# A change to a kernel

A Trainium2 kernel in raw Bass for eight cores. Each change is traced through the code before it is run; then its result is given, and at the end why.

## The inputs

From the reference program:

~~~python
D_MODEL = 1024
BATCH = 8
SEQ = 2048
DEPTH = 2
N_MIXERS = 2
N_RET_LAYERS = (DEPTH + 1) // 2
N_DSA_LAYERS = DEPTH // 2
RET_HEADS = 4
RET_DK = D_MODEL // RET_HEADS
RET_DV = 2 * RET_DK
RET_CHUNK = 128
RET_IN = 2 * RET_HEADS * RET_DK + 2 * RET_HEADS * RET_DV
ATT_HEADS = 8
ATT_DH = D_MODEL // ATT_HEADS
ATT_KV_HEADS = 2
IDX_HEADS = 8
IDX_DH = 64
TOPK_MAX = 256
Q_BLOCK = 64
DSA_IN = (ATT_HEADS * ATT_DH + 2 * ATT_KV_HEADS * ATT_DH
          + IDX_HEADS * IDX_DH + IDX_DH + IDX_HEADS)
D_FF = 4 * D_MODEL
ROPE_THETA = 10000.0
EPS = 1e-6
def setup_inputs(seed: int = 0) -> dict:
    key = jax.random.key(seed)
    ks = jax.random.split(key, 16)
    nrm = lambda k, shape, scale: jax.random.normal(k, shape, jnp.float32) * scale
    gain = lambda k, shape: 1.0 + 0.02 * jax.random.normal(k, shape, jnp.float32)
    x = jax.random.normal(ks[0], (BATCH, SEQ, D_MODEL), jnp.float32)
    positions = jnp.broadcast_to(jnp.arange(SEQ, dtype=jnp.int32), (BATCH, SEQ))
    return {
        "x": x,
        "positions": positions,
        "attn_norm": gain(ks[1], (DEPTH, D_MODEL)),
        "ret_w_in": nrm(ks[2], (N_RET_LAYERS, D_MODEL, RET_IN), D_MODEL ** -0.5),
        "ret_out_norm": gain(ks[3], (N_RET_LAYERS, RET_HEADS, RET_DV)),
        "ret_w_out": nrm(ks[4], (N_RET_LAYERS, RET_HEADS * RET_DV, D_MODEL), (RET_HEADS * RET_DV) ** -0.5),
        "dsa_w_in": nrm(ks[5], (N_DSA_LAYERS, D_MODEL, DSA_IN), D_MODEL ** -0.5),
        "dsa_q_norm": gain(ks[6], (N_DSA_LAYERS, ATT_DH)),
        "dsa_k_norm": gain(ks[7], (N_DSA_LAYERS, ATT_DH)),
        "dsa_kidx_norm": gain(ks[8], (N_DSA_LAYERS, IDX_DH)),
        "dsa_w_out": nrm(ks[9], (N_DSA_LAYERS, ATT_HEADS * ATT_DH, D_MODEL), (ATT_HEADS * ATT_DH) ** -0.5),
        "mlp_norm": gain(ks[10], (DEPTH, D_MODEL)),
        "mlp_w_up": nrm(ks[11], (DEPTH, D_MODEL, D_FF), D_MODEL ** -0.5),
        "mlp_w_down": nrm(ks[12], (DEPTH, D_FF, D_MODEL), D_FF ** -0.5),
    }
~~~

## The kernel

This version passes the check below. Parts that the changes do not touch are left out, as marked.

~~~python
import math
import numpy as np
import concourse.bass as bass
import concourse.mybir as mybir
from concourse.bass_utils import run_bass_kernel_spmd
F32 = mybir.dt.float32
BF16 = mybir.dt.bfloat16
I32 = mybir.dt.int32
ALU = mybir.AluOpType
AF = mybir.ActivationFunctionType
AX = mybir.AxisListType
NCORES = 8
S = 2048
D = 1024
NT = S // 128
# ... lines 16 to 20 left out
AH, ADH, AG = 8, 128, 2
IH, IDH = 8, 64
# ... lines 23 to 26 left out
TWO_PI = 2 * math.pi
FG = 1024
# ... lines 29 to 31 left out
WSC = IH ** -0.5 * IDH ** -0.5
HT = NT // 2
HS = S // 2
RUNS = [(0, 0), (0, 1), (1, 0), (1, 1)]
# ... lines 36 to 41 stand in the diff
NWO = WO + NBIS + 1
CBC = NWO + NBIS + 1
KB = 1024
BASE = 16512
def cost(u):
    kind = u[0]
    if kind == "ix":
# ... lines 49 to 55 stand in the diff
    total = [sum(cost(u) for u in s) or 1.0 for s in streams]
    total[-1] *= lead
    at, done = [0] * len(streams), [0.0] * len(streams)
    out = []
    while True:
        best = None
        for i, s in enumerate(streams):
            if at[i] < len(s) and (best is None or done[i] * total[best] < done[best] * total[i]):
                best = i
        if best is None:
            return out
        u = streams[best][at[best]]
        out.append(u)
        done[best] += cost(u)
        at[best] += 1
def work_retention():
# ... lines 72 to 87 left out
    out, ready = [("rload",), ("lq", 0), ("lv", 0)], []
# ... lines 89 to 97 left out
        ready = ready[2:]
# ... lines 99 to 120 left out
    u = [("oT", tiles[0])]
# ... lines 122 to 125 left out
    return with_norm(u, 1, {("oM", t, 1): t for t in tiles})
def work_mlp(l, half):
    run = RUNS.index((l, half))
    out = []
    for g in range(NG):
        G = run * NG + g
        for j in range(NJ):
            for tb in range(2):
                out.append(("up", G, j, tb))
                if g == 0 and run:
                    if j < HT // 2:
                        out.append(("xl", run, 2 * j + tb))
                if (j, tb) == (0, 1) and G:
                    out.append(("lm", G, 3))
                if (j, tb) == (4, 1) and G + 1 < 4 * NG:
                    out.append(("lm", G + 1, 0))
        down = []
        for part in range(2):
            for t in range(HT):
                down.append(("dn", G, part, t))
                if (part, t) == (0, 0) and G + 1 < 4 * NG:
                    down.append(("lm", G + 1, 1))
                if (part, t) == (1, 0) and G + 1 < 4 * NG:
                    down.append(("lm", G + 1, 2))
        if l == 0 and g == NG - 1:
            down = [("lg", 2, half)] + with_norm(down, 2, {("dn", G, 1, t): half * HT + t for t in range(HT)})
# ... lines 152 to 172 stand in the diff
    def index(qt):
        return [u for kb in range(qt // 4 + 1) for u in [("ix", qt, kb, hi) for hi in range(IH)] + [("ixf", qt, kb)]]
    def select(qt):
        return [("bp", qt)] + ([("bi", qt, k) for k in range(NBIS)] if qt >= 2 else []) + [("bf", qt)]
    def attend(qt):
        pairs = [(g, kt) for g in range(AG) for kt in range(qt + 1)]
        u = []
        for i in range(len(pairs) + 2):
            if i < len(pairs):
                u.append(("L", qt) + pairs[i])
            if i >= 2:
                g, kt = pairs[i - 2]
                u.append(("P", qt, g, kt))
                if kt == qt:
                    u.append(("ev", qt, g))
        return u
    twos = tiles[0::2]
    score_, search, mask, read = [], [], [], []
    for e in twos:
        first, second = select(e), select(e + 1)
        score_.append(index(e) + index(e + 1))
        search.append([u for i in range(max(len(first), len(second)) - 1)
                       for u in first[:-1][i:i + 1] + second[:-1][i:i + 1]])
        mask.append([first[-1], second[-1]])
        read.append(attend(e) + attend(e + 1))
    n = len(twos)
    read[n - 2].insert(8, ("ld", half))
    read[n - 1] = [("xb", tiles[0]), ("xb", tiles[1])] + read[n - 1]
    out = []
    for i in range(n + 2):
        out += merge(search[i - 1] if 1 <= i <= n else [], score_[i] if i < n else [], read[i - 2] if i >= 2 else [])
        out += mask[i - 1] if 1 <= i <= n else []
    last = [("lg", 3, half), ("xb", tiles[2])]
    for qt in tiles:
        last += [("xb", qt + 3)] if qt + 3 in tiles else []
        last += [("op", qt, 0), ("op", qt, 1)]
    return out + with_norm(last, 3, {("op", t, 1): t for t in tiles})
PHASES = [
# ... lines 211 to 217 stand in the diff
ORDER = [u for phase in PHASES for u in phase]
RING_OF = {"v": "chunk", "g": "chunk", "s": "chunk", "st": "chunk", "o": "chunk", "qk": "qk", "oM": "out", "up": "mlp",
           "dn": "mlp", "dP": "dsa", "ix": "dsa", "L": "dsa", "op": "dsa", "pv": "pv", "on": "on", "nT": "tp",
           "kt": "tp", "oT": "tp", "dT": "tp", "bf": "tp"}
RINGS = [
# ... lines 223 to 225 left out
    {"mlp": [0, 1], "dsa": [2, 3, 4], "pv": [5], "on": [6], "tp": [7]},
    {"mlp": [0, 1], "dsa": [2, 3, 4], "pv": [5], "on": [6], "tp": [7]},
# ... lines 228 to 230 left out
    kind = u[0]
# ... lines 232 to 240 left out
def bank_plan():
    bank, before, last = {}, {}, {}
# ... lines 243 to 253 left out
BANK, BEFORE = bank_plan()
def keys(*kinds):
    return [u for u in ORDER if u[0] in kinds]
class Mark:
    def __init__(self, nc, label, names, step=1):
        self.sem = nc.alloc_semaphore(label)
# ... lines 260 to 262 left out
    def at(self, *name):
        return self.sem, self.value[name[0] if len(name) == 1 else name]
    def up(self):
        return self.sem, self.step
def bc3(ap2d, n):
    return ap2d.unsqueeze(1).to_broadcast([ap2d.shape[0], n, ap2d.shape[1]])
# ... lines 269 to 276 left out
def build():
    nc = bass.Bass("TRN2", target_bir_lowering=False)
    dram = {name: nc.dram_tensor(name, shape, dty, kind="ExternalInput").ap() for name, shape, dty in ALL_INPUTS}
    K = {name: nc.dram_tensor(name, list(arr.shape), BF16 if arr.dtype != np.float32 else F32,
                              kind="ExternalInput").ap() for name, arr in consts().items()}
    out = nc.dram_tensor("out", [S, D], F32, kind="ExternalOutput").ap()
    xs0 = nc.dram_tensor("xs0", [S, D], F32, kind="Internal").ap()
# ... lines 284 to 291 stand in the diff
        return ap[t * 128:(t + 1) * 128, :]
    def sb(name, at, shape, dtype):
        return nc.alloc_sbuf_tensor_at(name, [128] + shape, dtype, offset=BASE + int(at * KB))
    ident = sb("ident", 0, [128], BF16)
    eps = sb("eps", 0.25, [1], F32)
# ... lines 297 to 299 left out
    pst = [sb("pst%d" % i, 0.75 + i * 0.125, [24], F32) for i in range(4)]
# ... lines 301 to 305 left out
    wall = sb("wall", 2.625, [NT, IH], F32)
    gq = sb("gq", 3.125, [ADH], F32)
    gk = sb("gk", 3.625, [ADH], F32)
    gki = sb("gki", 4.125, [IDH], F32)
# ... lines 310 to 352 left out
    ft = {f: sb("ft_" + f, at, [NT, w], F32) for f, w, at in (("sa", 64, 120.5), ("ca", 64, 124.5),
                                                              ("si", 32, 128.5), ("ci", 32, 130.5))}
# ... lines 355 to 361 left out
    kT = sb("kT", 120.5, [AG, S], BF16)
    vtm = sb("vtm", 128.5, [NT, AG * ADH], BF16)
    kiT = sb("kiT", 136.5, [S], BF16)
# ... lines 365 to 373 stand in the diff
    dwo = sb("dwo", 164.5, [AH, D], BF16)
    score = [[sb("score%d%d" % (half, i), (164.5, 172.5, 88.5 + 16 * half, 96.5 + 16 * half)[i], [S], F32)
              for i in range(4)] for half in range(2)]
# ... lines 377 to 382 left out
    pf = [nc.alloc_psum_tensor("pf%d" % i, [128, 512], F32) for i in range(8)]
# ... lines 384 to 389 left out
    def mark(label, names, step=1):
        return Mark(nc, label, names, step)
    def slots(label, n, names):
        names = list(names)
        return [Mark(nc, "%s%d" % (label, i), names[i::n], 16) for i in range(n)]
# ... lines 395 to 397 left out
    cin = mark("cin", ["all"], 16 * 9)
# ... lines 399 to 403 left out
    nhb = mark("nhb", norms)
    fills = [f for u in ORDER for f in fillings(u) if RING_OF[f[0]] == "tp"]
    tpd = mark("tpd", fills)
    tev = mark("tev", fills)
    setup = mark("setup", ["eps", "mhalf", "ones", "tau0"])
    gqin = mark("gqin", ["all"], 16)
    gq_s = mark("gq_s", ["scaled"])
# ... lines 411 to 438 left out
    xrst = slots("xrst", 2, range(HT, NT))
# ... lines 440 to 447 left out
    dn_p = mark("dn_p", [u[1:] for u in keys("dn")])
    dn_a = mark("dn_a", [u[1:] for u in keys("dn")])
    xin = [mark("xin%d" % i, range(1, 4), 64) for i in range(2)]
    xst = [mark("xst%d" % i, range(4), 64) for i in range(2)]
# ... lines 452 to 459 stand in the diff
    dp_at = {u: i for i, u in enumerate(dps)}
# ... lines 461 to 473 stand in the diff
    ix_s = mark("ix_s", [u for u in index if HEADS[u[2]] != "AP"])
    ix_c = mark("ix_c", [u for u in index if HEADS[u[2]] == "AP"])
    heads = {role: [u for u in index if HEADS[u[2]] == role] for role in HEADS}
# ... lines 477 to 497 left out
    l_e = mark("l_e", pairs)
# ... lines 499 to 502 left out
    ev_d = mark("ev_d", groups)
    op_p = mark("op_p", [u[1:] for u in keys("op")])
    op_a = mark("op_a", [u[1:] for u in keys("op")])
# ... lines 506 to 512 stand in the diff
        if i == 3:
            return xb[t % 4][:]
        if i == 1 and t >= HT:
            return xr[t % 2][:]
# ... lines 517 to 530 stand in the diff
    def index_keys(qt, kb):
        return kb * 512, min((qt + 1) * 128, (kb + 1) * 512)
    def sync_program(sp):
        for u in ORDER:
            kind = u[0]
            if kind == "rload":
                sp.dma_start(out=posi[:], in_=dram["positions"].partition_broadcast(128)).then_inc(posin.sem, 16)
                sp.dma_start(out=inv[:], in_=K["inv128"]).then_inc(posin.sem, 16)
                sp.dma_start(out=gain[0][:], in_=dram["attn_norm"][0].partition_broadcast(128)).then_inc(gin[0].sem, 16)
                sp.dma_start(out=ident[:], in_=K["ident"]).then_inc(cin.sem, 16)
                sp.dma_start(out=kdv[:], in_=K["kdv"]).then_inc(cin.sem, 16)
                sp.dma_start(out=epsq[:], in_=K["epsq"]).then_inc(cin.sem, 16)
                sp.dma_start(out=maskT[:], in_=K["maskT"]).then_inc(cin.sem, 16)
                sp.dma_start(out=gain_o[:], in_=dram["ret_out_norm"][0].rearrange("h d -> (h d)").partition_broadcast(
                    128)).then_inc(cin.sem, 16)
# ... lines 546 to 565 left out
            elif kind == "oT":
# ... lines 567 to 573 left out
                else:
                    if t >= HT + 2:
                        sp.wait_ge(*nhb.at(1, t - 2))
                        sp.wait_ge(*xrst[t % 2].at(t - 2))
                    sp.dma_start(out=xr[t % 2][:], in_=rows(dram["x"], t)).then_inc(*xain[t % 2].up())
            elif kind == "oM" and u[1] >= HT and u[2] == 1:
                t = u[1]
                sp.wait_ge(*om_a.at(t, 1))
                sp.dma_start(out=rows(xs0, t), in_=xr[t % 2][:]).then_inc(*xrst[t % 2].up())
            elif kind == "dtl":
                sp.wait_ge(*om_p.at(NT - 1, 1))
                with nc.allow_non_contiguous_dma(reason="positions by tile"):
                    sp.dma_start(out=dposi[:], in_=dram["positions"].rearrange("(t p) -> p t", p=128)).then_inc(
                        dtin.sem, 16)
# ... lines 588 to 596 stand in the diff
                    if half:
                        sp.wait_ge(*tpd.at("bf", HT - 1, 0))
                    sp.dma_start(out=gain[2][:], in_=dram["attn_norm"][1].partition_broadcast(128)).then_inc(
                        gin[2].sem, 16)
                else:
                    sp.wait_ge(*l_p.at(half * HT + HT - 1, 1, half * HT + HT - 1))
                    sp.dma_start(out=gain[3][:], in_=dram["mlp_norm"][1].partition_broadcast(128)).then_inc(
                        gin[3].sem, 16)
            elif kind == "xl":
                _, run, tl = u
                l, half = RUNS[run]
                if tl % 4 == 0:
                    sp.wait_ge(*xst[tl // 4].at(run - 1))
                    if run < 3:
                        sp.wait_ge(*nhb.at(2, RUNS[run - 1][1] * HT + tl + 3))
                t = half * HT + tl
                if l == 0:
                    sp.wait_ge(*xrst[t % 2].at(t))
                else:
                    sp.wait_ge(*xbst[t % 4].at(t))
                sp.dma_start(out=xacc[:, tl, :], in_=rows((xs0, xs2)[l], t)).then_inc(xin[tl // 4].sem, 16)
            elif kind == "dn" and u[1] % NG == NG - 1 and u[2] == 1:
                _, G, _, tl = u
                l, half = RUNS[G // NG]
                sp.wait_ge(*dn_a.at(G, 1, tl))
                sp.dma_start(out=rows((xs1, out)[l], half * HT + tl), in_=xacc[:, tl, :]).then_inc(xst[tl // 4].sem, 16)
            elif kind == "tl":
# ... lines 624 to 635 stand in the diff
                if qt % HT == 0:
                    sp.wait_ge(*ix_p.at(last, last // 4, IH - 1))
                    sp.wait_ge(*xst[0].at(half))
                elif qt % HT == 2:
                    sp.wait_ge(*ev_d.at(last, 1))
# ... lines 641 to 643 left out
                if qt >= 4:
                    sp.wait_ge(*xbst[qt % 4].at(qt - 4))
                    sp.wait_ge(*nhb.at(3, qt - 4))
                sp.dma_start(out=xb[qt % 4][:], in_=rows(xs1, qt)).then_inc(*xbin[qt % 4].up())
            elif kind == "op" and u[2] == 1:
                qt = u[1]
                sp.wait_ge(*op_a.at(qt, 1))
                sp.dma_start(out=rows(xs2, qt), in_=xb[qt % 4][:]).then_inc(*xbst[qt % 4].up())
        for i in range(2):
            sp.wait_ge(*xst[i].at(3))
    def tensor_program(pe):
        def fresh(f):
            if BEFORE[f] is not None:
# ... lines 657 to 662 stand in the diff
            return pf[BANK[f]][:].bitcast(BF16) if RING_OF[f[0]] == "tp" else pf[BANK[f]]
        def block_ready(i, t0):
            pe.wait_ge(tev.sem, max(tev.value["nT", i, t] for t in range(t0, t0 + 4)))
        for u in ORDER:
            kind = u[0]
            if kind == "nT":
                _, i, t = u
                if (i, t) == (0, 0):
                    pe.wait_ge(*cin.at("all"))
                pe.wait_ge(*nhb.at(i, t))
                to, of = fresh(u), hb[i][slot(i, t)]
                for k in range(KT):
                    ins = pe.transpose(out=to[:, k * 128:(k + 1) * 128], in_=of[:, k * 128:(k + 1) * 128],
                                       identity=ident[:])
                ins.then_inc(*tpd.up())
            elif kind == "qk":
                _, h, w, tb, dti = u
# ... lines 680 to 682 left out
                bank = fresh(u)
                wt = (wq, wk)[w][h % 2]
                for k in range(KT):
                    ins = pe.matmul(out=bank[:], lhsT=wt[:, k, dti * 128:(dti + 1) * 128],
                                    rhs=hT0[:, k, tb * 512:(tb + 1) * 512], start=(k == 0), stop=(k == KT - 1))
                ins.then_inc(*qk_p.up())
            elif kind == "kt":
                _, h, c4 = u
                pe.wait_ge(*ro_a.at(h, 1, c4, 1))
                to = fresh(u)
                for ci in range(4):
                    for dti in range(2):
                        c = c4 * 4 + ci
                        ins = pe.transpose(out=to[:, ci * 256 + dti * 128:ci * 256 + (dti + 1) * 128],
# ... lines 697 to 760 left out
            elif kind == "up":
                _, G, j, tb = u
# ... lines 763 to 767 left out
                bank = fresh(u)
                for k in range(KT):
                    ins = pe.matmul(out=bank[:], lhsT=wup[j // 4][:, k, j % 4 * 128:(j % 4 + 1) * 128],
# ... lines 771 to 773 left out
            elif kind == "dn":
                _, G, part, tl = u
# ... lines 776 to 779 left out
                bank = fresh(u)
                for j in range(NJ):
                    ins = pe.matmul(out=bank[:], lhsT=uT[:, j, tl * 128:(tl + 1) * 128], rhs=wdn[part][:, j, :],
                                    start=(j == 0), stop=(j == NJ - 1))
                ins.then_inc(*dn_p.up())
            elif kind == "dP":
                half, c, t = u[1:]
                c0, c1 = CH[c][:2]
                if t == half * HT:
                    pe.wait_ge(*winin[WIN_AT[c]].at(half, c))
                if c == CH_ORDER[0]:
                    pe.wait_ge(*tev.at("nT", 2, t))
                bank = fresh(u)
                wt = win[WIN_AT[c]]
                for k in range(KT):
                    ins = pe.matmul(out=bank[:, 0:c1 - c0], lhsT=hTh[1][half][:, k, t % HT * 128:(t % HT + 1) * 128],
                                    rhs=wt[:, k, 0:c1 - c0], start=(k == 0), stop=(k == KT - 1))
# ... lines 797 to 805 stand in the diff
                                       in_=qkr[dp_at[u[1:]] % 2][:, i * 128:(i + 1) * 128], identity=ident[:])
                ins.then_inc(*tpd.up())
            elif kind == "ix":
# ... lines 809 to 811 left out
                if (qt % HT, kb, hi) == (0, 0, 0):
                    pe.wait_ge(tev.sem, max(tev.value[f] for f in fills if f[0] == "dT" and f[1] == qt // HT))
                pe.matmul(out=fresh(u)[:, 0:k1 - k0], lhsT=qiT[po:po + 64, hi // 2, qt % HT * 128:(qt % HT + 1) * 128],
                          rhs=kiT[po:po + 64, k0:k1], start=True, stop=True).then_inc(*ix_p.up())
            elif kind == "bf":
                qt = u[1]
                pe.wait_ge(*b_d.at(qt, "mask"))
                for k8 in range(0, qt + 1, 8):
                    to = fresh(u + (k8,))
                    for j in range(min(8, qt + 1 - k8)):
                        ins = pe.transpose(out=to[:, j * 128:(j + 1) * 128],
                                           in_=nmask[qt % 2][:, (k8 + j) * 128:(k8 + j + 1) * 128], identity=ident[:])
                    ins.then_inc(*tpd.up())
            elif kind == "L":
                _, qt, g, kt = u
                pe.wait_ge(*tev.at("bf", qt, kt // 8 * 8))
                bank = fresh(u)
# ... lines 829 to 832 left out
            elif kind == "P":
# ... lines 834 to 836 left out
                if kt == 0:
                    pv, on = fresh(("pv", qt, g)), fresh(("on", qt, g))
# ... lines 839 to 852 left out
    def scalar_program(act):
        ups = {u[1:]: i for i, u in enumerate(keys("up"))}
        up_list = [u[1:] for u in keys("up")]
        for u in ORDER:
# ... lines 857 to 917 left out
            elif kind == "st" and u[2] > 0:
# ... lines 919 to 922 left out
                for dti in range(2):
                    act.wait_ge(*kv_a.at(h, c - 1, dti))
                    ins = act.activation(out=Sbf[c % 2][:, dti, :], in_=Tst[:, dti, :], func=AF.Copy, scale=cd)
# ... lines 926 to 936 left out
            elif kind == "oT":
                t = u[1]
                for half in range(2):
                    act.wait_ge(*tpd.at("oT", t, half))
                    if t >= 2:
                        act.wait_ge(*om_p.at(t - 2, 1))
                    act.copy(out=ogT[t % 2][:, half * 8:(half + 1) * 8, :],
                             in_=pb(u + (half,)).rearrange("p (k n) -> p k n", k=8)).then_inc(*tev.up())
            elif kind == "up":
# ... lines 946 to 949 left out
                act.activation(out=rl[n % 2][:], in_=pf[BANK[u]][:], func=AF.Relu).then_inc(*up_r.up())
            elif kind == "dt" and u[2] == 7:
                f = u[1]
# ... lines 953 to 1000 stand in the diff
                elif c == 2:
                    act.copy(out=kT[:, :, t * 128:(t + 1) * 128],
                             in_=pb(u)[:, 0:256].rearrange("p (g s) -> p g s", g=AG)).then_inc(*tev.up())
                elif c == 3:
                    act.copy(out=qiT[:, :, tl * 128:(tl + 1) * 128],
                             in_=pb(u)[:, 0:512].rearrange("p (a s) -> p a s", a=4)).then_inc(*tev.up())
                else:
                    act.copy(out=kiT[:, t * 128:(t + 1) * 128], in_=pb(u)[:, 0:128]).then_inc(*tev.up())
            elif kind == "ix" and HEADS[u[3]][0] == "A":
                _, qt, kb, hi = u
                k0, k1 = index_keys(qt, kb)
                bank = pf[BANK[u]]
                act.wait_ge(*ix_p.at(*u[1:]))
                if HEADS[hi] == "AD":
                    act.activation(out=bank[:, 0:k1 - k0], in_=bank[:, 0:k1 - k0], func=AF.Relu).then_inc(*ix_r.up())
# ... lines 1016 to 1021 left out
            elif kind == "bi" and u[1] % 2:
# ... lines 1023 to 1032 left out
                act.activation(out=nmask[1][:, 0:nkeys], in_=score[qt // HT][qt % 4][:, 0:nkeys], func=AF.Sign,
                               bias=bs[:, cur:cur + 1], scale=1.0, accum_out=bs[:, 4:5]).then_inc(*b_a.up())
                act.wait_ge(*b_a.at(qt, k, 0))
                act.activation(out=bs[:, 5:6], in_=bs[:, 4:5], func=AF.Sign, bias=bs[:, CBC:CBC + 1],
                               scale=1.0).then_inc(*b_a.up())
# ... lines 1038 to 1064 left out
    def vector_program(dve):
# ... lines 1066 to 1084 left out
        for u in ORDER:
# ... lines 1086 to 1155 left out
            elif kind == "oM":
                _, t, half = u
                sl = slice(half * 512, (half + 1) * 512)
                to = xacc[:, t, sl] if t < HT else xr[t % 2][:, sl]
# ... lines 1160 to 1162 left out
            elif kind == "dn":
                _, G, part, tl = u
# ... lines 1165 to 1175 left out
            elif kind == "dt":
# ... lines 1177 to 1179 left out
                if i == 0:
                    dve.wait_ge(*dtab.at("posf"))
                    if f != "sa":
                        dve.wait_ge(*dtrig.at({"ca": "sa", "si": "ca", "ci": "si"}[f]))
                    dve.tensor_tensor(out=a0, in0=bc_last(dposf[:], w), in1=bc3((inva if w == 64 else invi)[:], NT),
                                      op=ALU.mult).then_inc(*dtab.up())
                elif i == 1:
                    dve.wait_ge(*dtab.at(f, 0))
                    dve.tensor_scalar(out=a0, in0=a0, scalar1=math.pi / 2 if f[0] == "c" else 0.0, scalar2=None,
# ... lines 1189 to 1219 stand in the diff
                n, bank, w = block_at[qt, kb], pf[BANK[u]], wall[:, qt, hi:hi + 1]
                sc = score[qt // HT][qt % 4][:, k0:k1]
                if HEADS[hi] == "AD":
                    dve.wait_ge(*ix_r.at(*u[1:]))
                    dve.wait_ge(*ix_s.at(qt, kb, {1: 0, 3: 1, 5: 3, 7: 5}[hi]))
                    dve.scalar_tensor_tensor(out=sc, in0=bank[:, 0:k1 - k0], scalar=w, in1=sc, op0=ALU.mult,
                                             op1=ALU.add).then_inc(*ix_s.up())
                else:
                    dve.wait_ge(*ix_p.at(*u[1:]))
                    to = sc
                    if HEADS[hi] == "DP":
                        to = irl[2][:, 0:k1 - k0]
# ... lines 1232 to 1240 left out
            elif kind == "bp":
                qt = u[1]
                bs, sc = bst[qt % 2], score[qt // HT][qt % 4]
# ... lines 1244 to 1320 left out
    def gpsimd_program(pool):
# ... lines 1322 to 1327 left out
        for u in ORDER:
# ... lines 1329 to 1380 left out
            elif kind == "lm":
                _, G, part = u
                l, g = RUNS[G // NG][0], G % NG
                if part < 2:
                    if G:
                        pool.wait_ge(*up_p.at(G - 1, 4 * part + 3, 1))
                    c0 = g * FG + part * FG // 2
                    pool.dma_start(out=wup[part][:], in_=dram["mlp_w_up"][l][:, c0:c0 + FG // 2].rearrange(
                        "(k p) f -> p k f", p=128)).then_inc(*wupin[part].up())
                else:
                    if G:
                        pool.wait_ge(*dn_p.at(G - 1, part - 2, HT - 1))
                    c0 = (part - 2) * 512
# ... lines 1394 to 1396 left out
            elif kind == "up":
                _, G, j, tb = u
# ... lines 1399 to 1405 left out
            elif kind == "wl":
                _, half, c = u
                if c < 2:
                    pool.wait_ge(*dp_p.at(half, (3, 2)[c], half * HT + HT - 1))
                elif half == 0:
                    pool.wait_ge(*nhb.at(1, NT - 1))
                    pool.wait_ge(*xrst[0].at(NT - 2))
                    pool.wait_ge(*xrst[1].at(NT - 1))
                elif c == 4:
                    pool.wait_ge(*xbst[3].at(HT - 1))
                else:
                    pool.wait_ge(*op_p.at(HT - 1, 1))
                c0, c1 = CH[c][:2]
                pool.dma_start(out=win[WIN_AT[c]][:], in_=dsa_w_in[:, c0:c1].rearrange(
                    "(k p) f -> p k f", p=128)).then_inc(*winin[WIN_AT[c]].up())
            elif kind == "ld":
# ... lines 1422 to 1450 stand in the diff
                r = [irl[i][:, 0:k1 - k0] for i in range(3)]
                pool.wait_ge(*(ix_c if HEADS[hi] == "AP" else ix_s).at(*u[1:]))
                if HEADS[hi] == "AP":
                    i = 0 if hi == 2 else 1
                    pool.tensor_scalar(out=r[i], in0=r[i], scalar1=wall[:, qt, hi:hi + 1], scalar2=1.0, op0=ALU.mult,
                                       op1=ALU.mult).then_inc(*ix_w.up())
                    if i:
                        pool.wait_ge(*ix_w.at(*u[1:]))
                        pool.tensor_tensor(out=r[0], in0=r[0], in1=r[1], op=ALU.add).then_inc(*ix_a.up())
                else:
                    pool.wait_ge(*ix_a.at(qt, kb, 0))
                    pool.tensor_tensor(out=r[0], in0=r[0], in1=r[2], op=ALU.add).then_inc(*ix_a.up())
            elif kind == "ixf":
                _, qt, kb = u
                k0, k1 = index_keys(qt, kb)
                sc = score[qt // HT][qt % 4][:, k0:k1]
# ... lines 1467 to 1519 left out
~~~

## The check

Each version is built for the chip and then run in the instruction-level simulator with its race detector on. The run must end, and the outputs must be finite and agree with the reference within bounds. A version can fail by a data race, a semaphore race, a deadlock, NaN or inf, wrong values, a read of memory that it has not written, or a refusal by the build. The simulator fills memory that was never written with NaN and refuses most reads of bytes that still belong to an earlier tile.

## Change 1, to the kernel above

~~~diff
--- before.py
+++ after.py
@@ -36,6 +36,8 @@
 CH = {0: (0, 512, 4, 128, True), 1: (512, 1024, 4, 128, True), 2: (1024, 1536, 2, 128, True),
       3: (1536, 2048, 8, 64, False), 4: (2048, DSA_IN, 1, 64, True)}
 CH_ORDER = [3, 4, 2, 0, 1]
+GAINED = [(g, f, i) for g in "ikq" for f, i in (("c", 0), ("s", 1), ("c", 1), ("s", 0))]
+GAIN_OF = {4: "i", 2: "k", 0: "q", 1: "q"}
 WIN_AT = {3: 0, 2: 1, 0: 0, 1: 1, 4: 2}
 HEADS = ["D", "AD", "AP", "AD", "AP", "AD", "DP", "AD"]
 WO = 8
@@ -49,7 +51,7 @@
         return 0.7 * min(4, u[1] + 1 - 4 * u[2]) / 4
     if kind == "bi":
         return 1.0 + 0.13 * (u[1] + 1)
-    return {"up": 1.7, "dn": 1.7, "oT": 1.5, "oM": 3.4, "nT": 0.5, "dt": 1.2, "dP": 1.8, "dR": 0.8, "dT": 0.4,
+    return {"up": 1.7, "dn": 1.7, "oT": 1.5, "oM": 3.4, "nT": 0.5, "dt": 1.2, "dg": 1.6, "dP": 1.8, "dR": 0.6, "dT": 0.3,
             "v": 1.7, "g": 1.7, "s": 0.3, "st": 0.6, "o": 1.0, "qk": 1.7, "kt": 0.9, "bp": 4.0, "bf": 3.0, "L": 0.6, "P": 0.6, "ev": 1.5, "op": 2.2}.get(kind, 0.0)
 def merge(*streams, lead=1.0):
     streams = [s for s in streams if s]
@@ -152,21 +154,24 @@
         out += down
     return out
 def work_tables():
-    return [("dtl",)] + [("dt", f, i) for f in ("sa", "ca", "si", "ci") for i in range(8)] + [("dts",)]
+    return [("dtl",)] + [("dt", f, i) for f in ("sa", "ca", "si", "ci") for i in range(8)] + [("dts",)] + [
+        ("dg",) + u for u in GAINED] + [("tl", 0)]
 def work_project(half):
     tiles = range(half * HT, half * HT + HT)
     units = [(half, c, t) for c in CH_ORDER for t in tiles]
-    out = [("tl", half)]
-    for i in range(len(units) + 3):
+    out = [("tq", half)]
+    for i in range(len(units) + 4):
         if i < len(units):
             h, c, t = units[i]
             out.append(("dP",) + units[i])
             if t == half * HT and c in (4, 0):
                 out.append(("wl", half, 0 if c == 4 else 1))
-        if 1 <= i < len(units) + 1:
-            out.append(("dR",) + units[i - 1])
-        if i >= 3:
-            out.append(("dT",) + units[i - 3])
+        for kind, lag in (("dN", 3), ("dT", 2), ("dR", 1), ("dS", 2), ("dT", 4)):
+            if 0 <= i - lag < len(units):
+                u = units[i - lag]
+                if kind in ("dP", "dR") or (kind == "dT" and (lag == 2) == (u[1] == 3)) or (
+                        kind in ("dN", "dS") and u[1] != 3):
+                    out.append((kind,) + u)
     return out
 def work_attend(half):
     tiles = list(range(half * HT, half * HT + HT))
@@ -211,7 +216,7 @@
     work_retention(),
     [("lro",)] + [("lm", 0, i) for i in range(4)] + work_ret_out(0),
     merge(work_mlp(0, 0), work_ret_out(1) + work_tables() + [("wl", 0, c) for c in (3, 4, 2)]),
-    merge(work_mlp(0, 1), work_project(0) + work_attend(0) + [("wl", 1, c) for c in (3, 4, 2)], lead=1.1),
+    merge(work_mlp(0, 1), work_project(0) + work_attend(0) + [("wl", 1, c) for c in (3, 4, 2)] + [("tl", 1)], lead=1.1),
     merge(work_mlp(1, 0), work_project(1) + work_attend(1)),
     work_mlp(1, 1),
 ]
@@ -284,8 +289,9 @@
     xs1 = nc.dram_tensor("xs1", [S, D], F32, kind="Internal").ap()
     xs2 = nc.dram_tensor("xs2", [S, D], F32, kind="Internal").ap()
     og = nc.dram_tensor("og", [S, RH * RDV], BF16, kind="Internal").ap()
-    tabs = {f: nc.dram_tensor("tab_" + f, [128, NT * w], F32, kind="Internal").ap()
-            for f, w in (("sa", 64), ("ca", 64), ("si", 32), ("ci", 32))}
+    tab_names = ["c", "s"] + ["".join(map(str, u)) for u in GAINED]
+    tab_width = {f: 64 if f[0] in "kq" else 32 for f in tab_names}
+    tabs = {f: nc.dram_tensor("tab_" + f, [128, NT * tab_width[f]], F32, kind="Internal").ap() for f in tab_names}
     ret_w_in, ret_w_out = dram["ret_w_in"][0], dram["ret_w_out"][0]
     dsa_w_in, dsa_w_out = dram["dsa_w_in"][0], dram["dsa_w_out"][0]
     def rows(ap, t):
@@ -365,9 +371,15 @@
     qT = sb("qT", 140.5, [HT, AH, 128], BF16)
     qiT = sb("qiT", 156.5, [4, HS], BF16)
     win = [sb("win%d" % i, (164.5, 172.5, 206.5)[i], [KT, (512, 512, DSA_IN - 2048)[i]], BF16) for i in range(3)]
-    tb_ = {f: sb("tb_" + f, at, [HT, w], F32) for f, w, at in (("sa", 64, 180.5), ("ca", 64, 182.5),
-                                                               ("si", 32, 184.5), ("ci", 32, 185.5))}
-    raw = [sb("raw%d" % i, 186.5 + 2 * i, [512], F32) for i in range(3)]
+    dg_at = [sb("dg%d" % i, 132.5 + 4 * i, [NT, 64], F32) for i in range(3)]
+    tb_ = {}
+    for f in tab_names:
+        if tab_width[f] == 32:
+            at = 140.5 + tab_names.index(f)
+        else:
+            at = {"k": 146.5, "q": 180.5}[f[0]] + 2 * (tab_names.index(f) - tab_names.index(f[0] + "c0"))
+        tb_[f] = sb("tb_" + f, at, [HT, tab_width[f]], F32)
+    raw = [sb("raw%d" % i, 188.5 + 2 * i, [512], F32) for i in range(2)]
     sq = [sb("sq%d" % i, 192.5 + 2 * i, [512], F32) for i in range(2)]
     rt = [[sb("rt%d%d" % (i, j), 196.5 + 4 * i + j, [256], F32) for j in range(4)] for i in range(2)]
     qkr = [sb("qkr%d" % i, 204.5 + i, [512], BF16) for i in range(2)]
@@ -452,8 +464,10 @@
     dtin = mark("dtin", ["all"], 16 * 3)
     dtab = mark("dtab", ["posf"] + [u[1:] for u in keys("dt") if u[2] < 8])
     dtrig = mark("dtrig", ["sa", "ca", "si", "ci"])
-    dtst = mark("dtst", ["all"], 64)
-    tbin = mark("tbin", range(2), 64)
+    dtst = mark("dtst", ["all"], 32)
+    dg_p = mark("dg_p", GAINED)
+    dgst = slots("dgst", 3, GAINED)
+    tbin = {c: mark("tbin%d" % c, range(2), 32 if c == 3 else 64) for c in (3, 4, 2, 0)}
     chunks_d = [u[1:] for u in keys("wl")]
     winin = [mark("winin%d" % i, [u for u in chunks_d if WIN_AT[u[1]] == i], 16) for i in range(3)]
     dps = [u[1:] for u in keys("dP")]
@@ -461,13 +475,14 @@
     normed = [u for u in dps if CH[u[1]][4]]
     normed_at = {u: i for i, u in enumerate(normed)}
     dp_p = mark("dp_p", dps)
-    dp_c = mark("dp_c", dps)
+    dp_x = mark("dp_x", [u + (i,) for u in dps for i in range(2)])
     dp_q = mark("dp_q", normed)
+    dp_v = mark("dp_v", [u for u in dps if u[1] in (2, 4)])
     dp_r = mark("dp_r", normed)
     dp_e = mark("dp_e", normed)
     dp_i = mark("dp_i", normed)
-    rp_p = mark("rp_p", [u + (i,) for u in dps for i in range(6)])
-    ki_c = mark("ki_c", [u for u in dps if u[1] == 4])
+    rp_p = mark("rp_p", dps)
+    dp_n = mark("dp_n", normed)
     dwoin = mark("dwoin", range(2), 16)
     index = [u[1:] for u in keys("ix")]
     ix_p = mark("ix_p", index)
@@ -506,7 +521,7 @@
     xbin = slots("xbin", 4, tiles)
     xbst = slots("xbst", 4, tiles)
     emptied = {"v": v_c, "g": g_s, "s": s_m, "st": kv_a, "o": o_g, "qk": qk_s, "oM": om_a, "up": up_r, "dn": dn_a,
-               "dP": dp_c, "ix": ix_s, "L": l_e, "op": op_a, "pv": ev_d, "on": ev_d}
+               "dP": None, "ix": ix_s, "L": l_e, "op": op_a, "pv": ev_d, "on": ev_d}
     def x_tile(i, t):
         if i == 0:
             return xb0[t % 3][:]
@@ -517,14 +532,26 @@
         return xacc[:, t % HT, :]
     def slot(i, t):
         return t % len(hb[i])
-    def ready(u):
-        half, c, t = u
-        _, _, nh, hd, _ = CH[c]
-        f = "a" if hd == 128 else "i"
-        m = dp_at[u]
-        x3 = raw[m % 3][:, 0:nh * hd].rearrange("p (h d) -> p h d", h=nh)
-        to = qkr[m % 2][:, 0:nh * hd].rearrange("p (h d) -> p h d", h=nh)
-        return x3, nh, hd // 2, tb_["c" + f][:, t % HT, :], tb_["s" + f][:, t % HT, :], to
+    def tables_of(u):
+        _, c, t = u
+        if c == 3:
+            names = ["c", "s", "c", "s"]
+        else:
+            names = [GAIN_OF[c] + f for f in ("c0", "s1", "c1", "s0")]
+        return [bc3(tb_[f][:, t % HT, :], CH[c][2]) for f in names]
+    def halves(buf, u):
+        _, _, nh, hd, _ = CH[u[1]]
+        x3 = buf[:, 0:nh * hd].rearrange("p (h d) -> p h d", h=nh)
+        return x3[:, :, 0:hd // 2], x3[:, :, hd // 2:hd]
+    def space_free(eng, half):
+        eng.wait_ge(*nhb.at(1, NT - 1))
+        eng.wait_ge(*nhb.at(2, half * HT + HT - 1))
+        if half:
+            eng.wait_ge(*nhb.at(3, HT - 1))
+            for i in range(4):
+                eng.wait_ge(*xbst[i].at(HT - 4 + i))
+            eng.wait_ge(*tpd.at("nT", 3, HT - 1))
+        eng.wait_ge(*tpd.at("nT", 2, half * HT + HT - 1))
     def products(u):
         _, _, nh, hd, _ = CH[u[1]]
         return [r[:, 0:nh * hd // 2].rearrange("p (h d) -> p h d", h=nh) for r in rt[dp_at[u] % 2]]
@@ -588,9 +615,15 @@
                 sp.dma_start(out=inva[:], in_=K["inv64"].partition_broadcast(128)).then_inc(dtin.sem, 16)
                 sp.dma_start(out=invi[:], in_=K["inv32"].partition_broadcast(128)).then_inc(dtin.sem, 16)
             elif kind == "dts":
-                for f in ("sa", "ca", "si", "ci"):
-                    sp.wait_ge(*dtrig.at(f))
-                    sp.dma_start(out=tabs[f], in_=ft[f][:].rearrange("p t d -> p (t d)")).then_inc(dtst.sem, 16)
+                for f in "sc":
+                    sp.wait_ge(*dtrig.at(f + "i"))
+                    sp.dma_start(out=tabs[f], in_=ft[f + "i"][:].rearrange("p t d -> p (t d)")).then_inc(dtst.sem, 16)
+            elif kind == "dg":
+                f, i = "".join(map(str, u[1:])), GAINED.index(u[1:])
+                w = tab_width[f]
+                sp.wait_ge(*dg_p.at(*u[1:]))
+                sp.dma_start(out=tabs[f].rearrange("p (t d) -> p t d", d=w), in_=dg_at[i % 3][:, :, 0:w]).then_inc(
+                    *dgst[i % 3].up())
             elif kind == "lg":
                 _, i, half = u
                 if i == 2:
@@ -624,12 +657,28 @@
                 half = u[1]
                 if half == 0:
                     sp.wait_ge(*dtst.at("all"))
+                    for i in range(3):
+                        sp.wait_ge(*dgst[i].at(*GAINED[9 + i]))
+                    sp.wait_ge(*nhb.at(1, NT - 1))
+                    for i in range(2):
+                        sp.wait_ge(*xrst[i].at(NT - 2 + i))
+                else:
+                    sp.wait_ge(*op_p.at(HT - 1, 1))
+                for c in (3, 4, 2):
+                    for f in tab_names:
+                        if f[0] in {3: "cs", 4: "i", 2: "k"}[c]:
+                            w = HT * tab_width[f]
+                            sp.dma_start(out=tb_[f][:].rearrange("p t d -> p (t d)"),
+                                         in_=tabs[f][:, half * w:(half + 1) * w]).then_inc(tbin[c].sem, 16)
+            elif kind == "tq":
+                half = u[1]
                 sp.wait_ge(*nhb.at(2, half * HT + HT - 1))
                 sp.wait_ge(*tpd.at("nT", 2, half * HT + HT - 1))
-                for f in ("ca", "sa", "ci", "si"):
-                    w = HT * (64 if f[1] == "a" else 32)
-                    sp.dma_start(out=tb_[f][:].rearrange("p t d -> p (t d)"),
-                                 in_=tabs[f][:, half * w:(half + 1) * w]).then_inc(tbin.sem, 16)
+                for f in tab_names:
+                    if f[0] == "q":
+                        w = HT * tab_width[f]
+                        sp.dma_start(out=tb_[f][:].rearrange("p t d -> p (t d)"),
+                                     in_=tabs[f][:, half * w:(half + 1) * w]).then_inc(tbin[0].sem, 16)
             elif kind == "xb":
                 qt = u[1]
                 half, last = qt // HT, qt // HT * HT + HT - 1
@@ -657,6 +706,11 @@
                 kind = BEFORE[f][0]
                 if RING_OF[kind] == "tp":
                     pe.wait_ge(*tev.at(*BEFORE[f]))
+                elif kind == "dP":
+                    v = BEFORE[f][1:]
+                    pe.wait_ge(*dp_x.at(*v, 1))
+                    if v[1] != 3:
+                        pe.wait_ge(*(dp_v if v[1] in (2, 4) else dp_q).at(*v))
                 else:
                     m = ix_c if kind == "ix" and HEADS[BEFORE[f][3]] == "AP" else emptied[kind]
                     pe.wait_ge(*m.at(*BEFORE[f][1:]))
@@ -797,9 +851,7 @@
                 ins.then_inc(*dp_p.up())
             elif kind == "dT":
                 half, c, t = u[1:]
-                pe.wait_ge(*rp_p.at(half, c, t, 5))
-                if c == 4:
-                    pe.wait_ge(*ki_c.at(half, c, t))
+                pe.wait_ge(*(rp_p if c == 3 else dp_n).at(half, c, t))
                 to = fresh(u)
                 for i in range({0: 4, 1: 4, 2: 2, 3: 4, 4: 1}[c]):
                     ins = pe.transpose(out=to[:, i * 128:(i + 1) * 128],
@@ -953,48 +1005,51 @@
                 act.wait_ge(*dtab.at(f, 7))
                 act.activation(out=ft[f][:], in_=da0[:, :, 0:64 if f[1] == "a" else 32], func=AF.Sin).then_inc(
                     *dtrig.up())
-            elif kind == "dP":
+            elif kind == "dP" and CH[u[2]][4]:
                 half, c, t = u[1:]
-                m, (c0, c1, nh, hd, with_stats) = dp_at[u[1:]], CH[c]
-                w, bank = nh * hd, pf[BANK[u]]
-                if (c, t) == (CH_ORDER[0], half * HT):
-                    if half == 0:
-                        act.wait_ge(*nhb.at(1, NT - 1))
-                        act.wait_ge(*nhb.at(2, HT - 1))
-                    else:
-                        act.wait_ge(*nhb.at(2, NT - 1))
-                        act.wait_ge(*nhb.at(3, HT - 1))
-                        for i in range(4):
-                            act.wait_ge(*xbst[i].at(HT - 4 + i))
-                        act.wait_ge(*tpd.at("nT", 3, HT - 1))
-                    act.wait_ge(*tpd.at("nT", 2, half * HT + HT - 1))
+                _, _, nh, hd, _ = CH[c]
+                w, bank, n = nh * hd, pf[BANK[u]], normed_at[u[1:]]
+                if (c, t) == (CH_ORDER[1], half * HT):
+                    space_free(act, half)
                 act.wait_ge(*dp_p.at(*u[1:]))
-                if with_stats:
-                    n = normed_at[u[1:]]
-                    if n >= 2:
-                        act.wait_ge(*dp_r.at(*normed[n - 2]))
-                    act.activation(out=sq[n % 2][:, 0:w], in_=bank[:, 0:w], func=AF.Square,
-                                   scale=1.0 / math.sqrt(hd)).then_inc(*dp_q.up())
-                    if c == 2:
-                        act.copy(out=vtm[:, t, :], in_=bank[:, w:512])
-                    elif c == 4:
-                        act.activation(out=wall[:, t, :], in_=bank[:, w:w + IH], func=AF.Copy, scale=WSC)
-                    st = pst[n % 4]
-                    if n == 0:
-                        act.wait_ge(*setup.at("eps"))
-                    act.wait_ge(*dp_r.at(*u[1:]))
-                    act.activation(out=st[:, 8:8 + nh], in_=st[:, 0:nh], func=AF.Sqrt, bias=eps[:, 0:1],
-                                   scale=1.0).then_inc(*dp_e.up())
-                else:
-                    if m >= 3:
-                        act.wait_ge(*rp_p.at(*dps[m - 3], 3))
-                    act.copy(out=raw[m % 3][:, 0:w], in_=bank[:, 0:w]).then_inc(*dp_c.up())
+                if n >= 2:
+                    act.wait_ge(*dp_r.at(*normed[n - 2]))
+                act.activation(out=sq[n % 2][:, 0:w], in_=bank[:, 0:w], func=AF.Square,
+                               scale=1.0 / math.sqrt(hd)).then_inc(*dp_q.up())
+                if c == 2:
+                    act.copy(out=vtm[:, t, :], in_=bank[:, w:512]).then_inc(*dp_v.up())
+                elif c == 4:
+                    act.activation(out=wall[:, t, :], in_=bank[:, w:w + IH], func=AF.Copy, scale=WSC).then_inc(
+                        *dp_v.up())
+            elif kind == "dS":
+                _, _, nh, _, _ = CH[u[2]]
+                st = pst[normed_at[u[1:]] % 4]
+                if normed_at[u[1:]] == 0:
+                    act.wait_ge(*setup.at("eps"))
+                act.wait_ge(*dp_r.at(*u[1:]))
+                act.activation(out=st[:, 8:8 + nh], in_=st[:, 0:nh], func=AF.Sqrt, bias=eps[:, 0:1],
+                               scale=1.0).then_inc(*dp_e.up())
+            elif kind == "dN":
+                c, m = u[2], dp_at[u[1:]]
+                _, _, nh, hd, _ = CH[c]
+                st = pst[normed_at[u[1:]] % 4]
+                act.wait_ge(*dp_i.at(*u[1:]))
+                act.wait_ge(*rp_p.at(*u[1:]))
+                if m >= 2:
+                    act.wait_ge(*tpd.at("dT", *dps[m - 2]))
+                for h in range(2 if c == 4 else nh):
+                    i = 0 if c == 4 else h
+                    ins = act.activation(out=qkr[m % 2][:, h * hd:(h + 1) * hd], in_=raw[m % 2][:, i * hd:(i + 1) * hd],
+                                         func=AF.Copy, scale=st[:, 16 + i:17 + i])
+                ins.then_inc(*dp_n.up())
             elif kind == "dT":
                 half, c, t = u[1:]
                 tl = t % HT
                 act.wait_ge(*tpd.at(*u))
                 if half and t == HT:
                     act.wait_ge(*op_p.at(HT - 1, 1))
+                if (c, t) == (0, half * HT):
+                    act.wait_ge(*dp_x.at(half, 2, half * HT + HT - 1, 1))
                 if c < 2:
                     act.copy(out=qT[:, tl, 4 * c:4 * c + 4, :],
                              in_=pb(u)[:, 0:512].rearrange("p (h q) -> p h q", h=4)).then_inc(*tev.up())
@@ -1189,31 +1244,35 @@
                                       op0=ALU.add).then_inc(*dtab.up())
                 else:
                     turns(dtab, a0, dki[:, :, 0:w], dkf[:, :, 0:w], (f,), i)
-            elif kind == "dP" and CH[u[2]][4]:
-                _, _, nh, hd, _ = CH[u[2]]
-                n, st = normed_at[u[1:]], pst[normed_at[u[1:]] % 4]
-                dve.wait_ge(*dp_q.at(*u[1:]))
-                if n >= 4:
-                    dve.wait_ge(*dp_c.at(*normed[n - 4]))
-                dve.tensor_reduce(out=st[:, 0:nh], in_=sq[n % 2][:, 0:nh * hd].rearrange("p (h d) -> p h d", h=nh),
-                                  axis=AX.X, op=ALU.add).then_inc(*dp_r.up())
-            elif kind == "dR" and CH[u[2]][4]:
+            elif kind == "dR":
                 half, c, t = u[1:]
-                m, n = dp_at[u[1:]], normed_at[u[1:]]
-                _, _, nh, hd, _ = CH[c]
-                st, g, bank = pst[n % 4], {2: gk, 4: gki}.get(c, gq), pf[BANK["dP", half, c, t]]
+                m = dp_at[u[1:]]
+                _, _, nh, hd, with_stats = CH[c]
+                if with_stats:
+                    n = normed_at[u[1:]]
+                    st = pst[n % 4]
+                    dve.wait_ge(*dp_q.at(*u[1:]))
+                    if n >= 4:
+                        dve.wait_ge(*dp_n.at(*normed[n - 4]))
+                    dve.tensor_reduce(out=st[:, 0:nh], in_=sq[n % 2][:, 0:nh * hd].rearrange("p (h d) -> p h d", h=nh),
+                                      axis=AX.X, op=ALU.add).then_inc(*dp_r.up())
+                if (c, t) == (CH_ORDER[0], half * HT):
+                    space_free(dve, half)
+                if t == half * HT and c != 1:
+                    dve.wait_ge(*tbin[c].at(half))
+                if m >= 2:
+                    dve.wait_ge(*rp_p.at(*dps[m - 2]))
+                dve.wait_ge(*dp_p.at(*u[1:]))
+                x1, x2 = halves(pf[BANK["dP", half, c, t]], u[1:])
+                tv, tb = products(u[1:]), tables_of(u[1:])
+                dve.tensor_tensor(out=tv[0], in0=x1, in1=tb[0], op=ALU.mult)
+                dve.tensor_tensor(out=tv[1], in0=x2, in1=tb[1], op=ALU.mult).then_inc(*dp_x.up())
+                dve.tensor_tensor(out=tv[2], in0=x2, in1=tb[2], op=ALU.mult)
+                dve.tensor_tensor(out=tv[3], in0=x1, in1=tb[3], op=ALU.mult).then_inc(*dp_x.up())
+            elif kind == "dS":
+                nh, st = CH[u[2]][2], pst[normed_at[u[1:]] % 4]
                 dve.wait_ge(*dp_e.at(*u[1:]))
                 dve.reciprocal(out=st[:, 16:16 + nh], in_=st[:, 8:8 + nh]).then_inc(*dp_i.up())
-                if c < 2:
-                    dve.wait_ge(*gq_s.at("scaled"))
-                if m >= 3:
-                    dve.wait_ge(*rp_p.at(*dps[m - 3], 3))
-                dve.wait_ge(*dp_i.at(*u[1:]))
-                for h in range(nh):
-                    ins = dve.scalar_tensor_tensor(out=raw[m % 3][:, h * hd:(h + 1) * hd],
-                                                   in0=bank[:, h * hd:(h + 1) * hd], scalar=st[:, 16 + h:17 + h],
-                                                   in1=g[:], op0=ALU.mult, op1=ALU.mult)
-                ins.then_inc(*dp_c.up())
             elif kind == "ix" and "D" in HEADS[u[3]]:
                 _, qt, kb, hi = u
                 k0, k1 = index_keys(qt, kb)
@@ -1422,29 +1481,35 @@
                 half = u[1]
                 pool.wait_ge(*b_d.at(half * HT + HT - 3, "mask"))
                 pool.dma_start(out=dwo[:], in_=dsa_w_out.rearrange("(j p) n -> p j n", p=128)).then_inc(*dwoin.up())
+            elif kind == "dg":
+                g, f, half = u[1:]
+                n = GAINED.index(u[1:])
+                w = 32 if g == "i" else 64
+                gain_ = {"i": gki, "k": gk, "q": gq}[g]
+                if n == 0:
+                    pool.wait_ge(*cin.at("all"))
+                    for trig in dtrig.names:
+                        pool.wait_ge(*dtrig.at(trig))
+                if n >= 3:
+                    pool.wait_ge(*dgst[n % 3].at(*GAINED[n - 3]))
+                if g == "q":
+                    pool.wait_ge(*gq_s.at("scaled"))
+                pool.tensor_tensor(out=dg_at[n % 3][:, :, 0:w], in0=ft[f + ("i" if g == "i" else "a")][:],
+                                   in1=bc3(gain_[:, half * w:(half + 1) * w], NT), op=ALU.mult).then_inc(*dg_p.up())
             elif kind == "dR":
                 half, c, t = u[1:]
                 m = dp_at[u[1:]]
-                x3, nh, hw, cb, sb_, to = ready(u[1:])
-                x1, x2, tv, cb, sb_ = x3[:, :, 0:hw], x3[:, :, hw:2 * hw], products(u[1:]), bc3(cb, nh), bc3(sb_, nh)
-                pool.wait_ge(*dp_c.at(*u[1:]))
-                if (c, t) == (CH_ORDER[0], half * HT):
-                    pool.wait_ge(*tbin.at(half))
+                tv = products(u[1:])
+                y1, y2 = halves(qkr[m % 2] if c == 3 else raw[m % 2], u[1:])
                 if m >= 2:
-                    pool.wait_ge(*rp_p.at(*dps[m - 2], 5))
-                    pool.wait_ge(*tpd.at("dT", *dps[m - 2]))
-                pool.tensor_tensor(out=tv[0], in0=x1, in1=cb, op=ALU.mult).then_inc(*rp_p.up())
-                pool.tensor_tensor(out=tv[1], in0=x2, in1=sb_, op=ALU.mult).then_inc(*rp_p.up())
-                pool.tensor_tensor(out=tv[2], in0=x2, in1=cb, op=ALU.mult).then_inc(*rp_p.up())
-                pool.tensor_tensor(out=tv[3], in0=x1, in1=sb_, op=ALU.mult).then_inc(*rp_p.up())
-                pool.wait_ge(*rp_p.at(*u[1:], 1))
-                pool.tensor_tensor(out=to[:, :, 0:hw], in0=tv[0], in1=tv[1], op=ALU.subtract).then_inc(*rp_p.up())
-                pool.wait_ge(*rp_p.at(*u[1:], 3))
-                pool.tensor_tensor(out=to[:, :, hw:2 * hw], in0=tv[2], in1=tv[3], op=ALU.add).then_inc(*rp_p.up())
-                if c == 4:
-                    pool.wait_ge(*rp_p.at(*u[1:], 5))
-                    q = qkr[m % 2]
-                    pool.tensor_copy(out=q[:, 64:128], in_=q[:, 0:64]).then_inc(*ki_c.up())
+                    if c == 3:
+                        pool.wait_ge(*tpd.at("dT", *dps[m - 2]))
+                    elif dps[m - 2][1] != 3:
+                        pool.wait_ge(*dp_n.at(*dps[m - 2]))
+                pool.wait_ge(*dp_x.at(*u[1:], 0))
+                pool.tensor_tensor(out=y1, in0=tv[0], in1=tv[1], op=ALU.subtract)
+                pool.wait_ge(*dp_x.at(*u[1:], 1))
+                pool.tensor_tensor(out=y2, in0=tv[2], in1=tv[3], op=ALU.add).then_inc(*rp_p.up())
             elif kind == "ix" and "P" in HEADS[u[3]]:
                 _, qt, kb, hi = u
                 k0, k1 = index_keys(qt, kb)
~~~

### Trace

1. Hunks in order.
 - `GAINED` (12 triples), `GAIN_OF`, costs.
 - Work lists: `dg`, `tl` 0 in phase 2, `tl` 1 in phase 3, `tq`; `work_project` gains `dN` and `dS`.
 - DRAM: 14 `tabs`. SBUF: `dg_at` x3, new `tb_` places, `raw` cut to two.
 - Marks: `dg_p`, `dgst`, four `tbin`, `dp_x`, `dp_v`, `dp_n`; `dp_c` and `ki_c` go.
 - Helpers `tables_of`, `halves`, `space_free`.
 - SP: `dts`, `dg`, `tl`, `tq`. PE: `fresh`, `dT`. ACT: `dP`, `dS`, `dN`, `dT`. DVE: `dR` multiplies straight from PSUM. Pool: `dg`, shorter `dR`.

2. Rotation algebra. The tables for k are `kc0, ks1, kc1, ks0`. The products are x1·c·g1, x2·s·g2, x2·c·g2 and x1·s·g1; pool forms tv0−tv1 and tv2+tv3. The per-head factor from `st[:, 16+i]` comes afterwards in `dN` and commutes with the rotation. For c == 4, `range(2)` with `i = 0` writes columns 0-63 and 64-127, which replaces the removed `tensor_copy`. Values agree.

3. Table space. `tab_names` indices 0 to 5 are 32 wide: 8·32·4 = 1 KiB each, 140.5 to 146.5. The k tables are 2 KiB each, 146.5 to 154.5. The q tables fill 180.5 to 188.5; `raw` fills 188.5 to 192.5, where `sq` begins. The first two groups lie under `qT` (140.5 to 156.5). Can `qT` overwrite a table still needed? ACT's first c == 0 copy waits on `dp_x.at(half, 2, half * HT + HT - 1, 1)`, which follows every c = 3, 4 and 2 product on DVE. Closed. In the other direction, `tl` 1 waits on `op_p.at(HT - 1, 1)`, after the half-0 `L` matmuls.

4. `dg_at` spans 132.5 to 144.5, over `vtm`, `kiT` and the first `tb_`. Pool waits on all `dtrig` values before its first write. `tl` 0 waits on `dtst` and the last three `dgst` marks, so no `tb_` load precedes the stores. ACT's `vtm` write comes after a `dp_r` which DVE posts only after its `tbin[3]` wait. The scratch tensors of the trigonometry and the places of `xb` and `hb` are left out, so their overlap cannot be checked.

5. DMA counts. `dts` issues two DMAs, 32. `tl` issues 2, 4 and 4, matching steps 32, 64 and 64; `tq` issues 4, for 64. DVE waits at the first tile of c = 3, 4, 2 and 0. Half 1's increments start after `op_p`, which follows the half-0 waits through PE. Counts are consistent.

6. `tq` 1 reaches 186.5 to 188.5, formerly `raw`, with fewer waits than `space_free`. It waits on `nhb.at(2, 15)` and `tpd.at("nT", 2, 15)`. Phase 3 uses `lead=1.1`, so attention ends near 91 per cent of the MLP, while the second-half `dn` units start near 94 per cent; norm 3 of half 0 is therefore earlier in `ORDER`. Only the `xbst` stores are uncovered, and the printed lines do not place `xb` there.

7. Does the deeper pipeline deadlock? At step i, PE's `dP(i)` needs bank i−3, released by DVE `dR(i-3)` of step i−2. ACT `dN(i-3)` needs `dS(i-3)` of step i−1, pool `dR(i-3)` of step i−2, and `dT(i-5)`, issued by step i−1. DVE `dR(i-1)` needs `dN(i-5)` of step i−2. PE `dT(i-4)` needs `dN(i-4)` of step i−1. Every wait points earlier in `ORDER`, so no cycle appears.

8. Buffer reuse. `rt` is rewritten after `rp_p.at(*dps[m - 2])`. `raw` waits on `dp_n` of m−2, skipped when m−2 is c = 3, which never wrote `raw`. Writes to `qkr` wait on `tpd.at("dT", ...)` for m−2, on pool for c = 3 and on ACT otherwise. `pst` waits on `dp_n` of n−4, and `sq` on `dp_r` of n−2. PE reads `qkr` after `rp_p` or `dp_n`. All closed.

9. The `dP` banks. Before, DVE's multiply waited on `dp_e` and `dp_i`; ACT posts `dp_e` after its `vtm` or `wall` read in its FIFO, so all ACT reads of that bank were over. That ordering has gone from `dR`. What replaces it for c = 2? ACT issues `Square` with `dp_q`, then `act.copy(out=vtm[:, t, :], in_=bank[:, w:512]).then_inc(*dp_v.up())`. DVE waits on `dp_q.at(*u[1:])`, reduces `sq`, then waits on `tbin`, `rp_p` of m−2 and `dp_p`, and reads `bank` columns 0 to 255.

10. Does any of those waits imply `dp_v` of the same unit? `dp_q` comes before the copy. `dp_n.at(*normed[n - 4])` belongs to unit m−4, whose `dN` ACT issues at step m−1, before `dP(m)`. `rp_p` of m−2 and `dp_p` are also earlier. None implies it. `dp_v` is awaited only in PE's `fresh`, which protects the next matmul and not DVE. The same gap exists for c = 4, where ACT reads `bank[:, w:w + IH]`.

11. Do disjoint columns and two reads excuse it? The Trainium skill's PSUM page says ScalarE and VectorE reading one bank in the same quadrant collide, reads against reads included and at disjoint columns. Here both use all 128 partitions of one 2 KiB bank. The overlap is near in time too: the copy of 256 columns costs about (172+256)/1.2 = 357 ns, the reduction about (58+256)/0.96 = 327 ns, both released at about the end of `Square`. The reduction separates them by time only, over 16 c = 2 tiles.

12. Other bank users: for c = 0 and 1, `Square` is ACT's only read and DVE waits on `dp_q`; for c = 3 only DVE reads. `fresh` waits on both readers, since `dp_x(…, 1)` is paired with `dp_v` or `dp_q`. Those are sound.

13. Weighing. Algebra, counts, reuse and waiting order hold on the printed lines. The fault found is the unordered ACT and DVE access to one PSUM bank for c = 4 and c = 2, met first at c = 4 of half 0. It should be reported as a bank conflict; the remaining doubt is whether the detector treats two reads as one. The forecast is a race.

Verdict before the run: it fails with a data race (chance of passing: 40 in 100).

### Result

The version failed with a data race.

~~~text
PsumBankConflict: PSUM bank conflict (core 0): DVE READ(pf4) and the earlier Activation READ(pf4) both use PSUM bank 4, partitions 0-31, and nothing orders them: the earlier instruction is Activation instruction #529 and engine DVE is only synchronized with Activation instructions through #528.
Prior Instruction I-16065 : ACT Activation out=[dt.float32@wall_70_set:[[128, 128], [1, 8]]] in=[dt.float32@pf4_set+64:[[512, 128], [1, 8]], 0, 0.04419417382415922, 0] func=ActivationFunctionType.Copy  update:S[dp_v]++1
Current Instruction I-21563 : DVE TensorTensor out=[dt.float32@rt00_206_set:[[256, 128], [1, 32]]] in=[dt.float32@pf4_set:[[512, 128], [1, 32]], dt.float32@tb_ic0_190_set:[[256, 128], [1, 32]]] op=AluOpType.mult 
~~~

## Why change 1 failed

Another version passed the same check. Against the failing version:

~~~diff
--- before.py
+++ after.py
@@ -707,10 +707,7 @@
                 if RING_OF[kind] == "tp":
                     pe.wait_ge(*tev.at(*BEFORE[f]))
                 elif kind == "dP":
-                    v = BEFORE[f][1:]
-                    pe.wait_ge(*dp_x.at(*v, 1))
-                    if v[1] != 3:
-                        pe.wait_ge(*(dp_v if v[1] in (2, 4) else dp_q).at(*v))
+                    pe.wait_ge(*dp_x.at(*BEFORE[f][1:], 1))
                 else:
                     m = ix_c if kind == "ix" and HEADS[BEFORE[f][3]] == "AP" else emptied[kind]
                     pe.wait_ge(*m.at(*BEFORE[f][1:]))
@@ -1262,7 +1259,7 @@
                     dve.wait_ge(*tbin[c].at(half))
                 if m >= 2:
                     dve.wait_ge(*rp_p.at(*dps[m - 2]))
-                dve.wait_ge(*dp_p.at(*u[1:]))
+                dve.wait_ge(*(dp_v if c in (2, 4) else dp_p).at(*u[1:]))
                 x1, x2 = halves(pf[BANK["dP", half, c, t]], u[1:])
                 tv, tb = products(u[1:]), tables_of(u[1:])
                 dve.tensor_tensor(out=tv[0], in0=x1, in1=tb[0], op=ALU.mult)
~~~

For c == 4, ACT runs `Square` (posting `dp_q`) and then `act.activation(out=wall[:, t, :], in_=bank[:, w:w + IH], ...)`, which posts `dp_v`. DVE's `dR` waits on `dp_q` and `dp_p`, then runs `dve.tensor_tensor(out=tv[0], in0=x1, in1=tb[0], op=ALU.mult)` on the same bank. Neither wait covers the `wall` copy.

The message shows this pair: the ACT Copy of `pf4_set+64`, 8 columns, updating `dp_v`, is instruction #529, and DVE is ordered only through #528, which is likely the `Square`. The c == 2 `vtm` copy had the same gap (not run past the first report).

The kernel before the change was protected by DVE's waits on `dp_e` and `dp_i`: ACT posted `dp_e` after the copy, in its strict FIFO. The change moved the multiply ahead of those.

The repair, `dve.wait_ge(*(dp_v if c in (2, 4) else dp_p).at(*u[1:]))`, orders the multiply after the copy. This is a real cure, and `dp_v` still implies `dp_p`, because ACT waited on that first. The other hunk only drops waits of PE's `fresh` that `dp_x` then implies.

The deciding rule is in the message and on the Trainium skill's PSUM page: two engines on one bank and quadrant at once collide, reads against reads and disjoint columns included. On a chip, accesses that overlap raise `PSUM_COLLISION` and mostly return wrong data. Whether they overlap in time is not run.

The trace in hindsight. Steps 9 to 11 decided it: the lost `dp_e` and `dp_i` waits, no remaining wait that implies `dp_v`, and a collision between reads. Step 13 named c == 4 of half 0 as first, and `pf4` with `tb_ic0` fits that.

No step's conclusion is false; one figure of step 6 is loose. Recounted and holding: the table places to 146.5, 154.5 and 188.5, the 32 and 64 DMA steps, the lags of step 7, 357 and 327 ns, and 16 tiles. The 327 ns uses a row that the skill's VectorE page says under-predicts, so the chip overlap stays an estimate. The result settles the doubt about two reads.

Step 4's scratch overlap and step 6's `xb` place rest on left-out lines. Step 6's 91 and 94 per cent come from the cost model, but the 94 counts `up` and `dn` units alone: with eight `nT` units at 0.5 it is nearer 92, which is still after 91. The passing version does not have the c == 2 gap.

To carry over. When a change makes VectorE read a PSUM bank earlier or directly, list every ScalarE read of that bank, and check that a VectorE wait covers the last of them and not only the one that feeds its data.
